# A change to a kernel

A Trainium2 kernel in raw Bass. Each change is traced through the code before it is run; then its result is given, and at the end why.

## The inputs

From the reference program:

~~~python
D_MODEL = 1024
BATCH = 1
SEQ = 128
DEPTH = 2
DEC_BATCH = 1
DEC_SEQ = 512
PAST_LEN = 128
GRID_W = 64
NORM_EPS = 1e-6
D_FF = 4 * D_MODEL
N_EVEN = (DEPTH + 1) // 2
N_ODD = DEPTH // 2
HEAD_DIM = 64
A_HEADS = 8
A_KV_HEADS = 2
A_WIDTH = A_HEADS * HEAD_DIM
A_KV_WIDTH = A_KV_HEADS * HEAD_DIM
Q_BLOCK = 128
ROPE_THETA = 10000.0
ATTN_SCALE = HEAD_DIM ** -0.5
B_HEADS = 8
B_DK = 64
B_DV = 64
B_FDIM = B_HEADS * B_DK
B_VDIM = B_HEADS * B_DV
B_CHUNK = 64
AB_SIZES = (A_WIDTH, A_KV_WIDTH, A_KV_WIDTH, B_FDIM, B_FDIM, B_FDIM, B_VDIM, B_VDIM)
AB_IN = A_WIDTH + 2 * A_KV_WIDTH + 3 * B_FDIM + 2 * B_VDIM
AB_OUT = A_WIDTH + B_VDIM
C_N = 64
C_HEADS = D_MODEL // C_N
DECAY_LORA = 64
AAA_LORA = 64
GATE_LORA = 128
LN_X_EPS = 64e-5
kernel_name = 'hybrid_dit_gqa_hgrn2_rwkv7_step'
~~~

The reference program's inputs, by name, type and shape:

~~~text
x_prompt: float32 [1, 128, 1024]
x_sample: float32 [1, 512, 1024]
cache_attn_k: float32 [1, 1, 128, 2, 64]
cache_attn_v: float32 [1, 1, 128, 2, 64]
state_hgrn_fwd: float32 [1, 1, 8, 64, 64]
state_hgrn_bwd: float32 [1, 1, 8, 64, 64]
state_rwkv_fwd: float32 [1, 1, 16, 64, 64]
state_rwkv_bwd: float32 [1, 1, 16, 64, 64]
c: float32 [1, 1024]
c_ctx: float32 [1024]
ada_w: float32 [2, 1024, 6144]
ada_b: float32 [2, 6144]
norm1_w: float32 [2, 1024]
norm2_w: float32 [2, 1024]
ab_w_in: float32 [1, 1024, 3328]
ab_w_out: float32 [1, 1024, 1024]
attn_q_norm: float32 [1, 64]
attn_k_norm: float32 [1, 64]
hgrn_lb: float32 [2, 512]
hgrn_g_norm: float32 [1, 64]
rwkv_mix: float32 [1, 6, 1024]
rwkv_wr: float32 [1, 1024, 1024]
rwkv_wk: float32 [1, 1024, 1024]
rwkv_wv: float32 [1, 1024, 1024]
rwkv_wo: float32 [1, 1024, 1024]
rwkv_w0: float32 [1, 2, 1024]
rwkv_w1: float32 [1, 2, 1024, 64]
rwkv_w2: float32 [1, 2, 64, 1024]
rwkv_a0: float32 [1, 2, 1024]
rwkv_a1: float32 [1, 2, 1024, 64]
rwkv_a2: float32 [1, 2, 64, 1024]
rwkv_g1: float32 [1, 1024, 128]
rwkv_g2: float32 [1, 128, 1024]
rwkv_k_k: float32 [1, 1024]
rwkv_k_a: float32 [1, 1024]
rwkv_r_k: float32 [1, 16, 64]
rwkv_ln_w: float32 [1, 1024]
rwkv_ln_b: float32 [1, 1024]
mlp_w1: float32 [2, 1024, 4096]
mlp_w2: float32 [2, 4096, 1024]
~~~

## The kernel

This version passes the check below. Parts that the changes do not touch are left out, as marked.

~~~python
from contextlib import ExitStack
import numpy as np
import concourse.bass as bass
from concourse import mybir
F32 = mybir.dt.float32
F32R = mybir.dt.float32r
ALU = mybir.AluOpType
ACT = mybir.ActivationFunctionType
AXX = mybir.AxisListType.X
P = 128
D = 1024
KT = D // P
NS, NP_ = 512, 128
T = NS + NP_
TT_ = T // P
# ... lines 16 to 56 left out
    both = np.stack([np.cos(ang), np.sin(ang)]).astype(np.float32)
    both = np.repeat(both, 2, axis=2)
    both = np.concatenate([both, both], axis=2)
# ... lines 60 to 65 left out
U_MIX = 42
U_S = 50
U_R, U_RK, U_RV, U_MID, U_XI = 16, 24, 32, 40, 43
# ... lines 69 to 84 left out
def program(nc, a, o):
    with ExitStack() as ctx:
# ... lines 87 to 101 left out
        PS = ctx.enter_context(nc.psum_tensor("psum", [P, 8, 512], F32))
        sems = {}
        def S(name):
            if name not in sems:
                sems[name] = ctx.enter_context(nc.semaphore(name))
            return sems[name]
# ... lines 108 to 154 left out
        for l in range(LAYERS):
            if l == 0:
                ada_stage(0)
                w = a["ab_w_in"][0]
                tm = [("tm", 0, t) for t in range(TT_)]
                add_stage("in", [(cols(w, 2304, 512), 8, 512, tm),
                                 (cols(w, 512, 256), 8, 256, [("tmk", 1, t) for t in range(TT_)] + [("cm", 0, U_K)]),
# ... lines 162 to 167 left out
                add_stage("out0", [(cols(a["ab_w_out"][0], 512 * b, 512), 8, 512, cm_tiles(4 * b, 4)) for b in range(2)])
            else:
                bl = [("lora_w1", 8, 128, cm_tiles(U_MID, 1)), ("lora_a1", 8, 128, cm_tiles(U_MID + 1, 1)),
                      (cols(a["rwkv_g1"][0], 0, 128), 8, 128, cm_tiles(U_MID + 2, 1))]
                bl += [(cols(a["rwkv_wv"][0], 512 * b, 512), 8, 512, [("tm", b, t) for t in range(TT_)]) for b in range(2)]
                for u, n in ((U_R, "rwkv_wr"), (U_RK, "rwkv_wk")):
                    bl += [(cols(a[n][0], 512 * b, 512), 8, 512, cm_tiles(u + 4 * b, 4)) for b in range(2)]
                add_stage("proj", bl)
                add_stage("out1", [(cols(a["rwkv_wo"][0], 512 * b, 512), 8, 512, cm_tiles(4 * b, 4)) for b in range(2)])
        first_block, first_tile, tiles_upto, nb, nt = {}, {}, [0], 0, 0
        for name in order:
            first_block[name], first_tile[name] = nb, nt
# ... lines 180 to 184 left out
        def loaded(b):
            if b == first_block["out1"]:
                return S("out1_loaded")
            return S(f"apart_loaded{b % 2}" if apart(b) else f"ring_loaded{b % 2}")
        def slot(b, kt, n):
            s = 28 * T + (b % 2) * SLOT if apart(b) else RING + (b % 2) * SLOT
            if b == first_block["out1"]:
                s = U_XI * T
            return flat(s, kt * n).rearrange("p (k n) -> p k n", k=kt)
        loads = [0, 0]
        loaded_at = {}
        def load_blocks(sp, name, after=lambda i: None, skip=0):
            for i, (w, kt, n, _) in enumerate(stages[name]):
# ... lines 198 to 202 left out
                dst = slot(b, kt, n)
                if w in ("lora_w1", "lora_a1"):
                    src = a["rwkv_w1" if w == "lora_w1" else "rwkv_a1"][0]
                    parts = [(dst[:, :, 64 * d:64 * d + 64], src[d].rearrange("(k p) n -> p k n", p=P)) for d in range(2)]
                else:
                    parts = [(dst, w)]
                for x, y in parts:
                    sp.dma_start(x, y).then_inc(loaded(b), 16)
                after(i)
        per = [0, 0]
        b = 0
        for name in order:
            for blk in stages[name]:
                if apart(b) or b == first_block["out1"]:
                    loaded_at[b] = 16
                else:
                    per[b % 2] += 2 if isinstance(blk[0], str) else 1
                    loaded_at[b] = 16 * per[b % 2]
                b += 1
        def fast_step(n, k, operands):
            wh, wl, xh, xl = operands
            for term, (wx, xx) in enumerate(((wh, xh), (wh, xl), (wl, xh))):
                for g in range(2):
# ... lines 226 to 236 stand in the diff
                b = first_block[name] + i
                pe.wait_ge(loaded(b), loaded_at[b])
                w = slot(b, kt, cn)
                for kind, j, _x in tiles:
# ... lines 241 to 247 stand in the diff
                        if n in fast_of:
                            wh, wl, xh, xl, x0 = fast_operands(name, n)
                            if k == 0:
                                pe.wait_ge(S("fast_low"), fast_of[n] + 1)
                            if x0 is not None:
                                pe.wait_ge(S("fast_x"), x0 + k + 1)
                            last = fast_step(n, k, (wh, wl, xh, xl))
                        elif kind == "cm":
                            lw = w[:, k, 128 * j:128 * j + 128]
                            mm(PS[:, pb, 0:NS], lw, act(i, k)[:, 0:NS], **se)
                            last = mm(PS[:, pb + 1, 0:NP_], lw, act(i, k)[:, NS:T], **se)
                        elif kind == "tm":
                            last = mm(PS[:, pb, 0:cn], act(i, k)[:, 128 * _x:128 * _x + 128], w[:, k, :], **se)
                        else:
                            last = mm(PS[:, pb, 0:128], act(i, k)[:, 128 * _x:128 * _x + 128], w[:, k, 128:256], **se)
                    last.then_inc(S("tile_product"), 1)
                    after(n)
                    n += 1
        def tile_list(name):
            n = first_tile[name]
            for i, (_, kt, cn, tiles) in enumerate(stages[name]):
                for t in tiles:
                    yield n, i, t
                    n += 1
        FAST = ('in', 'out0', 'proj', 'out1')
        fast_of, fast_n, fast_first = {}, [], {}
        for name in FAST:
            fast_first[name] = len(fast_n)
            for n, i, (kind, _j, _x) in tile_list(name):
                if kind == "cm" and stages[name][i][2] > 128:
                    fast_of[n] = len(fast_n)
                    fast_n.append((n, i, _j))
        def rounded(name, offset, k, n):
            return in_arena(name, offset, [P, k, n], F32R)[:, :, :]
        def pieces(name, offsets):
            return [rounded(f"{name}_w{q}", off, KT, P) for q, off in enumerate(offsets)]
        IN_W = pieces("in", (60 * T, 60 * T + 1024))
        IN_T = rounded("in_t", U_S * T, 2, T)
        IN_H, IN_L = rounded("in_h", U_H * T, KT, T), rounded("in_l", 42 * T, KT, T)
# ... lines 287 to 296 stand in the diff
        PROJ_H = [rounded(f"proj_h{q}", (U_XI + 8 * q) * T, KT, T) for q in range(2)]
        PROJ_L = [rounded("proj_l0", U_RK * T, KT, T), rounded("proj_l1", U_H * T, KT, T)]
        fast_x0, x0 = {}, 0
        for name in FAST:
            fast_x0[name] = x0
            x0 += 2 * KT if name == "proj" else KT
        def fast_operands(name, n):
            q = fast_of[n] - fast_first[name]
            x0 = fast_x0[name] if q == 0 else None
            wl = fast_low_in_place(n)
            if name == "in":
                return IN_W[q % 2], wl, lambda k: IN_H[:, k, :], lambda k: IN_L[:, k, :], x0
            if name == "proj":
                half = q // 8
# ... lines 311 to 317 stand in the diff
        def fast_low_in_place(n):
            _n, i, j = fast_n[fast_of[n]]
            name = next(x for x in FAST if first_tile[x] <= n < first_tile[x] + sum(len(b[3]) for b in stages[x]))
            b = first_block[name] + i
            x = LOW_OUT1 if b == first_block["out1"] else (LOW_RING if stages[name][i][2] == 512 else LOW_RING2)[b % 2]
            return x[:, :, 128 * j:128 * j + 128]
        def fast_raw(f):
            n, i, j = fast_n[f]
            name = next(x for x in FAST if first_tile[x] <= n < first_tile[x] + sum(len(b[3]) for b in stages[x]))
            b = first_block[name] + i
            return name, n, b, slot(b, KT, stages[name][i][2])[:, :, 128 * j:128 * j + 128]
# ... lines 329 to 335 stand in the diff
            name, n, _b, raw = fast_raw(f)
            w = fast_operands(name, n)
            dve.wait_ge(S("fast_high"), f + 1)
            V.tensor_tensor(w[1], raw, w[0], ALU.subtract).then_inc(S("fast_low"), 1)
        def tile_at(name, n):
            return next(t for m, _i, t in tile_list(name) if m == n)
        AROW = flat(U_S * T, 1024).rearrange("p (s n) -> p s n", s=2)
        def late(l, b):
            return l == 1 or b >= ADA_FIRST
        LATE = [(0, b) for b in range(ADA_FIRST, 12)] + [(1, b) for b in range(12)]
        AROWS = [AROW, flat((U_S + 12) * T, 1024).rearrange("p (s n) -> p s n", s=2)]
        def ada_bank(l, b):
            return 4 if late(l, b) else 6 + b % 2
        def ada_rows_pe(pe, l, b):
            i = first_block["ada1"] + LATE.index((l, b)) if late(l, b) else first_block["ada0"] + b
            pe.wait_ge(loaded(i), loaded_at[i])
            w = slot(i, 8, 512)
            if late(l, b):
                pe.wait_ge(S("ada_cols"), 12 * l + b)
            elif b >= 2:
# ... lines 356 to 366 left out
        def ada_act(act, l, b):
            act.wait_ge(S("tile_product"), (first_tile["ada1"] + LATE.index((l, b)) if late(l, b) else first_tile["ada0"] + b) + 1)
# ... lines 369 to 481 left out
        WHI = in_arena("weights_high", M_WH, [P, 2, WB], F32R)[:, :, :]
        WLO = in_arena("weights_low", M_WL, [P, 2, WB], F32R)[:, :, :]
# ... lines 484 to 486 left out
        def block_of(w, kt):
            return w.rearrange("p (k n) -> p k n", k=kt)
# ... lines 489 to 534 left out
        def mlp_sp(sp, l):
            for n, (grp, kind, b) in enumerate(BLOCKS):
                g = NBLK * l + n
                if l == 1 and n == 1:
                    sp.wait_ge(S("tile_product"), first_tile["out1"] + 2)
# ... lines 540 to 554 left out
        def mlp_pe(pe, l):
            def up(grp, b):
                g = NBLK * l + 8 * grp + b
                wh, wl = (tiles_of(x, g) for x in (WHI, WLO))
                if grp == 0 and b == 0:
                    pe.wait_ge(S("first_low"), l + 1)
                    for j, k in FIRST_STEPS:
                        if j == 0:
                            pe.wait_ge(S("norm_split"), KT * l + k + 1)
                        elif k == 0:
# ... lines 565 to 574 left out
                for j in range(2):
# ... lines 576 to 580 left out
                    for k in range(KT):
                        for term, (w, x) in enumerate(((wh, NH), (wh, NL), (wl, NH))):
# ... lines 583 to 586 left out
            def down(grp):
                h = 16 * group_n(l, grp)
                for i, q, k0, k1 in WALK:
                    slot_, o = Q_OF[q]
                    bank = bank_of(i, q)
                    if k0 == 0:
# ... lines 593 to 595 left out
                        elif q == 3 and i:
                            pe.wait_ge(S("down_evacuated"), added_n(l, grp, i, 5))
                        elif i == 0:
                            pe.wait_ge(S("up_evacuated"), TILES * l + 8 * grp + (7 if q in (1, 5) else 8))
                        elif i >= 2:
                            pe.wait_ge(S("down_evacuated"), added_n(l, grp, i - 2, 4))
                        elif group_n(l, grp):
# ... lines 603 to 606 left out
                    wh, wl = (slots_of(x)[:, slot_] for x in (WHI, WLO))
                    for k in range(k0, k1):
                        xh, xl = HBH[:, k, o - (o > H_B12), :], HBL[:, k, o, :]
                        for term, (w, x) in enumerate(((wh, xh), (wh, xl), (wl, xh))):
# ... lines 611 to 622 left out
        def up_high(act, l, grp, b):
# ... lines 624 to 627 left out
            elif grp:
# ... lines 629 to 640 left out
        def slot_high(act, l, grp, i, j):
            wait_loaded(act, NBLK * l + 8 * grp + 4 + i)
            if i:
                q = next(q for q, (x, _o) in Q_OF.items() if x == j)
# ... lines 645 to 824 left out
        def in_dve(dve, step):
# ... lines 826 to 830 left out
            f0 = fast_first["in"]
            fast_low(dve, f0)
            dve.wait_ge(S("in_split"), KT)
            dve.wait_ge(S("tile_product"), fast_n[f0][0])
            for k in range(KT):
                V.tensor_copy(IN_H[:, k, :], H[:, k, :]).then_inc(S("fast_x"), 1)
            n0 = first_tile["in"]
            fast_low(dve, f0 + 1)
            for n in range(n0 + 11, n0 + 31):
                i, x = n - n0, tile_at("in", n)[2]
                if i < 30:
                    fast_low(dve, fast_of[n + 1])
                if 11 <= i < 16:
                    qk_norm_dve(dve, i - 11)
                if 13 <= i < 18:
                    qk_rope_dve(dve, step, i - 13)
                if U_F <= x < U_F + 8:
                    dve.wait_ge(S("tile_evacuated"), n + 1)
                    p = (x - U_F) % 4
                    V.tensor_scalar(unit(x), unit(x), LB[:, 5, p:p + 1], LB[:, 4, p:p + 1], ALU.mult, ALU.add)
                elif i >= 23:
                    dve.wait_ge(S("gate_sigmoid"), i - 22)
                    V.tensor_tensor(in_halves(unit(x)), halves(2 * (n % 2)), in_halves(unit(U_S + n % 2)), ALU.mult).then_inc(S("tile_evacuated"), 1)
        def out_x(name, k):
            return unit((U_MIX if name == "out0" else U_R) + k)
# ... lines 856 to 861 stand in the diff
            V.tensor_tensor(OUT_L[int(name[-1])][k], out_x(name, k), OUT_H[int(name[-1])][k], ALU.subtract).then_inc(S("fast_x"), 1)
        OUT_AHEAD = {29 + k: ("x", k) for k in range(6)}
        OUT_AHEAD.update({37: ("w", 0), 38: ("w", 1), 39: ("x", 6)})
        def out_ahead_act(act, n):
            kind, k = OUT_AHEAD.get(n, (None, 0))
            if kind == "x":
                out_high(act, "out1", k)
            elif kind == "w":
                fast_high(act, fast_first["out1"] + k)
        def out_ahead_dve(dve, n):
            kind, k = OUT_AHEAD.get(n - 1, (None, 0))
            if kind == "x":
                out_low(dve, "out1", k)
            elif kind == "w":
                fast_low(dve, fast_first["out1"] + k)
        def residual_dve(dve, name, gate):
# ... lines 878 to 890 stand in the diff
                for half, g, t0, t1 in ((0, 0, 0, HN), (1, 0, HN, NS), (1, 1, NS, T)):
# ... lines 892 to 914 stand in the diff
                    second_tile_high(act, int(name[-1]))
            norm_rms(act, step, i)
        def evac_act(act, name, func, tm_dst, after=lambda n: None, gated=lambda x: False):
            first_gated = first_tile["in"] + 23
            for n, i, (kind, j, x) in tile_list(name):
                act.wait_ge(S("tile_product"), n + 1)
                pb = 2 * (n % 2)
                if gated(x) and kind == "cm":
                    if n - first_gated >= 2:
                        act.wait_ge(S("tile_evacuated"), n - 1)
                    A.activation(in_halves(unit(U_S + n % 2)), halves(pb), ACT.Sigmoid).then_inc(S("gate_sigmoid"), 1)
                    if n + 2 in fast_of and fast_raw(fast_of[n + 2])[0] == name:
                        fast_high(act, fast_of[n + 2])
                    continue
                if n in fast_of:
                    ins = A.activation(in_halves(unit(x)), halves(pb), func(x))
                elif kind == "cm":
                    ins = A.activation(unit(x), pair(pb), func(x))
                else:
                    dst, c = tm_dst(kind, j, x)
                    ins = A.activation(dst, PS[:, pb, 0:c], ACT.Copy)
                ins.then_inc(S("tile_evacuated"), 1)
                if n + 2 in fast_of and fast_raw(fast_of[n + 2])[0] == name:
                    fast_high(act, fast_of[n + 2])
                after(n)
        VA = unit(U_VA).rearrange("p (t c) -> p t c", t=TT_)
# ... lines 941 to 949 left out
        def qk_act(act, step, n):
            i = n - first_tile["in"]
# ... lines 952 to 979 left out
        def qk_pe(pe, n):
            i = n - first_tile["in"]
# ... lines 982 to 1017 left out
        ATT = [(hp, t) for hp in range(4) for t in range(TT_)]
# ... lines 1019 to 1024 left out
        def attn_pe(pe):
# ... lines 1026 to 1042 left out
            def values(m):
                hp, t = ATT[m]
                kt = keys_of(t) // 128
                pe.wait_ge(S("att_pt"), 2 * m + 2)
                if m:
                    pe.wait_ge(S("att_out"), m)
                vc = slice(64 * (hp // 2), 64 * (hp // 2) + 64)
                for j in range(kt):
                    v = VA[:, 4, vc] if t == 4 else (VA[:, j, vc] if j < 4 else CK[:, 1, vc])
                    for h, r in enumerate(HALF):
                        ins = mm(PS[r, 7, 0:128], v, PT[m % 2][:, h, 128 * j:128 * j + 128], start=j == 0, stop=j == kt - 1)
# ... lines 1054 to 1093 left out
        def attn_act(act):
# ... lines 1095 to 1108 left out
            def heads_out(m):
                hp, t = ATT[m]
                act.wait_ge(S("att_values"), m + 1)
                A.activation(unit(U_MIX + hp)[:, 128 * t:128 * t + 128], PS[:, 7, 0:128], ACT.Copy).then_inc(S("att_out"), 1)
# ... lines 1113 to 1127 left out
        VB = unit(U_VB, 4).rearrange("p u t -> p (u t)").rearrange("p (t c) -> p t c", t=TT_)
# ... lines 1129 to 1137 left out
        NH_ = 20
# ... lines 1139 to 1144 left out
        def hgrn_pe(pe):
            def scores(m):
                p, i = divmod(m, 5)
                pe.wait_ge(S("hgrn_staged"), 2 * p + 2)
# ... lines 1149 to 1157 left out
            def turned_keys(m):
# ... lines 1159 to 1165 left out
                ins.then_inc(S("hgrn_turned"), 1)
# ... lines 1167 to 1183 left out
            def outputs(m):
# ... lines 1185 to 1188 left out
                if m:
                    pe.wait_ge(S("hgrn_out"), 2 * m)
# ... lines 1191 to 1203 left out
            def norm(p):
                pe.wait_ge(S("hgrn_o_square"), p + 1)
                pe.wait_ge(S("hgrn_state"), min(5 * p + 8, NH_))
                mm(PS[:, 6, 0:NS], bd64, ON[:, 1, 0:NS])
                mm(PS[:, 7, 0:NP_], bd64, ON[:, 1, NS:T]).then_inc(S("hgrn_o_sum"), 1)
            ada_turn_pe(pe, *LATE[0])
            ada_rows_pe(pe, *LATE[1])
            scores(0)
            turned_keys(0)
            increments(0)
            for m in range(NH_):
                if m + 1 < NH_:
                    scores(m + 1)
                    if (m + 1) % 5:
                        turned_keys(m + 1)
                if ada_turn_of(m) is not None:
                    ada_turn_pe(pe, *ada_turn_of(m))
                outputs(m)
                if m + 1 < NH_ and (m + 1) % 5:
                    increments(m + 1)
                elif m + 1 < NH_:
                    turned_keys(m + 1)
                if m + 2 < NH_:
                    ada_rows_pe(pe, *LATE[m + 2])
                if m + 1 < NH_ and (m + 1) % 5 == 0:
# ... lines 1229 to 1235 stand in the diff
                    f = h_key(p, d)
                    dve.wait_ge(S("hgrn_log"), 2 * p + d + 1)
                    if p and d == 0:
                        dve.wait_ge(S("hgrn_staged"), 2 * p)
                    m = CON[:, C_SCAN:C_SCAN + T] if d == 0 else CON[:, C_SCAN + T:C_SCAN:-1]
                    x = HT[:, d, :] if d == 0 else HT[:, d, ::-1]
                    V.tensor_tensor_scan(EB[:, d, :] if d == 0 else EB[:, d, ::-1], m, x, 0.0,
                                         ALU.mult, ALU.add).then_inc(S("hgrn_cum"), 1)
                    step(V.tensor_scalar(f, f, -1.0, 1.0, ALU.mult, ALU.add))
            def scale(p, *which):
                q = unit(U_QB + p)
                if p >= 2:
                    dve.wait_ge(S("hgrn_out_psum"), 5 * (p - 1))
                for d in which:
                    dve.wait_ge(S("hgrn_decay"), 2 * p + d + 1)
                    V.tensor_copy(HDEC[:, p % 2, d, :], EB[:, d, (63 if d == 0 else 0)::64])
                    V.tensor_tensor(QDS[p % 2][:, d, :], q, EB[:, d, :], ALU.mult)
                    V.tensor_tensor(h_key(p, d), h_key(p, d), HT[:, d, :], ALU.mult).then_inc(S("hgrn_staged"), 1)
                    dve.wait_ge(S("hgrn_staged"), 2 * p + d + 1)
            def mask(m):
                dve.wait_ge(S("hgrn_scores"), m + 1)
# ... lines 1257 to 1281 left out
            def add_up(p):
                dve.wait_ge(S("hgrn_out"), 2 * 5 * (p + 1))
                V.tensor_tensor(ON[:, 0, :], OD[:, 0, :], OD[:, 1, :], ALU.add).then_inc(S("hgrn_o"), 1)
                dve.wait_ge(S("hgrn_o"), p + 1)
            def norm_gate(p):
                dve.wait_ge(S("hgrn_o_rms"), p + 1)
                step(V.scalar_tensor_tensor(ON[:, 0, :], ON[:, 0, :], PC[:, 2, R_GN:R_GN + 1], ON[:, 1, :], ALU.mult, ALU.mult))
                V.tensor_tensor(unit(U_MIX + 4 + p), ON[:, 0, :], unit(U_GB + p), ALU.mult).then_inc(S("hgrn_pair_done"), 1)
                dve.wait_ge(S("hgrn_pair_done"), p + 1)
            cumulate(0, 0, 1)
            ada_cols(dve, *LATE[0])
            scale(0, 0, 1)
            mask(0)
            states(0)
            for m in range(NH_):
                p, i = divmod(m, 5)
                if m + 1 < NH_:
                    mask(m + 1)
                if ada_turn_of(m) is not None:
                    ada_cols(dve, *ada_turn_of(m))
                if i == 0 and p:
                    add_up(p - 1)
                if i == 1 and p < 3:
                    cumulate(p + 1, 0)
                if i == 3 and p < 3:
                    scale(p + 1, 0)
                if m + 1 < NH_:
                    states(m + 1)
                if i == 1 and p < 3:
                    cumulate(p + 1, 1)
                if i == 2 and p:
# ... lines 1313 to 1322 stand in the diff
                if p:
                    act.wait_ge(S("hgrn_staged"), 2 * p)
                for d in range(2):
                    A.activation(HT[:, d, :], h_key(p, d), ACT.Ln).then_inc(S("hgrn_log"), 1)
            def decays(p, *which):
                for d in which:
                    act.wait_ge(S("hgrn_cum"), 2 * p + d + 1)
                    A.activation(HT[:, d, :], EB[:, d, :], ACT.Exp, scale=-1.0)
                    A.activation(EB[:, d, :], EB[:, d, :], ACT.Exp).then_inc(S("hgrn_decay"), 1)
            def key_rows(m):
                act.wait_ge(S("hgrn_turned"), m + 1)
                if m >= 2:
                    act.wait_ge(S("hgrn_ds"), m - 1)
                A.activation(HKT[:, m % 2, :, :].rearrange("p d c -> p (d c)"), PS[:, 2, 0:256], ACT.Copy).then_inc(S("hgrn_key_rows"), 1)
            def out(m):
                p, i = divmod(m, 5)
                act.wait_ge(S("hgrn_out_psum"), m + 1)
                if p:
                    act.wait_ge(S("hgrn_o"), p)
                for d in range(2):
                    t = tile_of(i, d)
                    A.activation(OD[:, d, 128 * t:128 * t + 128], PS[:, 3, 128 * d:128 * d + 128], ACT.Copy).then_inc(S("hgrn_out"), 1)
# ... lines 1345 to 1349 left out
                step(A.activation(ON[:, 1, :], pair(6), ACT.Ln, bias=EPSC[:, 0:1]))
                A.activation(ON[:, 1, :], ON[:, 1, :], ACT.Exp, scale=-0.5).then_inc(S("hgrn_o_rms"), 1)
            logs(0)
            ada_act(act, *LATE[0])
            decays(0, 0)
            decays(0, 1)
            ada_act(act, *LATE[1])
            key_rows(0)
            for m in range(NH_):
                p, i = divmod(m, 5)
                if m + 1 < NH_:
                    key_rows(m + 1)
                if i == 0 and p < 3:
                    logs(p + 1)
                if i == 2 and p < 3:
                    decays(p + 1, 0, 1)
                out(m)
                if m + 2 < NH_:
                    ada_act(act, *LATE[m + 2])
                if i == 0 and p:
# ... lines 1370 to 1377 stand in the diff
                    G.memset(HS[:, q, d, 8, :], 0.0).then_inc(S("hgrn_state_init"), 1)
            pool.wait_ge(S("hgrn_state_init"), 4)
            for p in range(4):
                pool.wait_ge(S("hgrn_staged"), 2 * p + 2)
                if p >= 2:
                    pool.wait_ge(S("hgrn_turned"), 5 * (p - 1))
                for d in range(2):
                    ins = G.tensor_tensor(KE[p % 2][:, d, :].rearrange("p (c x) -> p c x", c=NCH),
                                          h_key(p, d).rearrange("p (c x) -> p c x", c=NCH),
                                          HDEC[:, p % 2, d, :].unsqueeze(2).broadcast_to([P, NCH, 64]), ALU.mult)
                ins.then_inc(S("hgrn_key_end"), 1)
        def hgrn_sp(sp):
            def load(p):
                if p >= 2:
                    sp.wait_ge(S("hgrn_out_psum"), 5 * (p - 1))
                for d, n in enumerate(("state_hgrn_fwd", "state_hgrn_bwd")):
                    sp.dma_start(HS[:, p % 2, d, 0, :], a[n][0, 0, 2 * p:2 * p + 2].rearrange("h k v -> (h k) v"))\
                        .then_inc(S(f"hgrn_state_load{p % 2}"), 16)
            def final(p):
                sp.wait_ge(S("hgrn_state"), 5 * (p + 1))
# ... lines 1398 to 1405 left out
            load_blocks(sp, "out0")
            final(3)
        spans = [[U_H * T, (U_H + 8) * T], [(U_XI + 8) * T, AHEAD], [AHEAD + 1088, ARENA]]
# ... lines 1409 to 1425 left out
        UV = [take(512).rearrange("p (s j v) -> p s j v", s=2, j=4) for _ in range(2)]
        XV = [take(256).rearrange("p (s h v) -> p s h v", s=2, h=2) for _ in range(2)]
        XS = take(128).rearrange("p (d v) -> p d v", d=2)
        S2 = take(128).rearrange("p (d v) -> p d v", d=2)
        YD = [take(T) for _ in range(2)]
        BN = [take(T) for _ in range(2)]
        SWS, BCS, ADS, KKA = (flat((U_XI + 2 * x) * T, 2 * T) for x in range(4))
        SW, BC, AD = ([x[:, 0:T], x[:, T:2 * T]] for x in (SWS, BCS, ADS))
        KKN, (SQ, RT) = flat(AHEAD, T), (KKA[:, 0:T], KKA[:, T:2 * T])
        YS = take(T)
        STL = flat(AHEAD + T, 128).rearrange("p (d k) -> p d k", d=2)
        STO = take(128)
        LW = flat(AHEAD + T + 128, 256).rearrange("p (w c) -> p w c", w=2)
        G2 = take(256).rearrange("p (s c) -> p s c", s=2)
        pe_at = AHEAD + T + 384
        PE_ = flat(pe_at, 40).rearrange("p (s d c) -> p s d c", s=2, d=2)
        QD, A1, A2, DD = blocks4(2), blocks4(2), blocks4(3), blocks4(2)
        QO, TTs = ([blocks4(), blocks4()] for _ in range(2))
        P1, P3, IQ, IQ8, NT, Y1, Y2 = (blocks4() for _ in range(7))
        KB = [take(1024).rearrange("p (h d w x) -> p h d w x", h=2, d=2, w=2) for _ in range(2)]
        BTs = [take(512).rearrange("p (h d w x) -> p h d w x", h=2, d=2, w=2) for _ in range(2)]
        R, K = unit(U_R, 8), unit(U_RK, 8)
        RV = unit(U_RV, 8).rearrange("p u t -> p (u t)").rearrange("p (t c) -> p t c", t=TT_)
# ... lines 1449 to 1451 left out
        def stage_of_block(i):
            return next(s for s, (_, b0, b1) in enumerate(MIXES) if b0 <= i < b1)
        def proj_tiles_upto(s):
            return first_tile["proj"] + sum(len(b[3]) for b in stages["proj"][:MIXES[s][2]])
# ... lines 1456 to 1477 left out
        def mix_split(dve, step, s, k):
# ... lines 1479 to 1482 left out
            V.tensor_copy(PROJ_H[r][:, k, :], x).then_inc(S("fast_x"), 1)
# ... lines 1484 to 1495 left out
        def proj_dve(dve, step, cum, k_max, keys):
# ... lines 1497 to 1499 left out
            f0 = fast_first["proj"]
# ... lines 1501 to 1503 left out
            fast_low(dve, f0)
            fast_low(dve, f0 + 1)
            for k in range(KT):
                mix_dve(dve, step, 5, k)
                mix_split(dve, step, 5, k)
                if k < 6:
                    fast_low(dve, f0 + 2 + k)
            for f in range(f0 + 8, f0 + 16):
                fast_low(dve, f)
                if f == f0 + 12:
                    cum(0, 0)
                    cum(0, 1)
                elif f == f0 + 14:
# ... lines 1517 to 1528 left out
        def tiles2(x, i):
            t0, t1 = tile_of(i, 0), tile_of(i, 1)
            if x.shape[-1] == 2 * T:
                t1 += TT_
# ... lines 1533 to 1537 left out
        def slots2(at, q, i, x0, x1):
            z = [place(q, 2 * tile_of(i, d)) for d in range(2)]
            n = 128 * (NSLOT + z[1] - z[0]) + x1 - x0
            at += 128 * z[0] + x0
# ... lines 1542 to 1550 left out
        PE_ORDER = ("gate", "values", "k_sum", "mean", "B4", ("G", 2), ("s1", -1), ("final", -1), "B5", ("GR", 1), "x0", ("B1", 1), ("A1", 2), "u0",
                    "a", "bonus", "state", "prompt", "s0", ("B2", 1), "w", ("A2", 2), "x1", ("B3", 1), ("BT", 1), "u1", ("A3", 2), ("var", 1))
        DVE_ORDER = ("k_sum", "values", "B4", ("G", 2), ("s1", -1), "B5", "y_sum", "keys3", "keys0", "x0", ("GR", 1), "staging3", "staging1",
# ... lines 1554 to 1557 left out
        POOL_ORDER = (("A2", 1), ("x1", -1), ("G", 2), ("B0", 1), "x0", ("A1", 2))
        def run_iteration(n, order, tasks, side=None, aux={}):
            for entry in order:
# ... lines 1561 to 1569 left out
                elif what in aux:
# ... lines 1571 to 1573 left out
                elif what[0] in "xusy":
# ... lines 1575 to 1592 left out
        def rwkv_pe(pe):
# ... lines 1594 to 1607 left out
            def side(item):
# ... lines 1609 to 1619 left out
                elif kind == "k_sum":
                    pe.wait_ge(S("rwkv_k_square"), q + 1)
                    head_sums(SQ).then_inc(S("rwkv_k_sum"), 1)
                elif kind == "state":
# ... lines 1624 to 1627 left out
                elif kind == "final":
# ... lines 1629 to 1633 left out
                elif kind == "mean":
                    pe.wait_ge(S("rwkv_ysum"), q + 1)
                    head_sums(YS).then_inc(S("rwkv_mean"), 1)
                elif kind == "var":
                    pe.wait_ge(S("rwkv_yc_square"), q + 1)
                    head_sums(SQ2).then_inc(S("rwkv_var"), 1)
                elif kind == "gate":
                    pe.wait_ge(S("rwkv_gate_weights"), 16 * (q + 1))
                    wide(G2[:, q % 2, :], MID[:, 2, :]).then_inc(S("rwkv_gate"), 1)
                elif kind == "bonus":
                    pe.wait_ge(S("rwkv_bonus_raw"), q + 1)
                    head_sums(BN[q % 2]).then_inc(S("rwkv_bonus_psum"), 1)
                elif kind == "values":
                    for t in range(TT_):
# ... lines 1648 to 1760 left out
                for d, h, hh, c in each_dh(n, s):
                    ins = mm(PS[HALF[d], 4 + h, 64:128], TTs[n % 2][HALF[d], h, 0, hh, :], XS[HALF[d], h, :], start=False, stop=True, shared=True)
                ins.then_inc(S("rwkv_u_psum"), 1)
            def walk_s(n, s):
                k = 2 * n + s
                pe.wait_ge(S("rwkv_u"), k + 1)
                for d, h, hh, c in each_dh(n, s):
                    mm(PS[HALF[h], 4 + d, 192 + 64 * hh:256 + 64 * hh], UV[n % 2][:, s, 2 * d + h, :], KB[n % 2][:, h, d, hh, 64:128],
                       start=False, stop=True, shared=True)
                for d, h, hh, c in each_dh(n, s):
                    ins = mm(PS[HALF[h], 4 + d, 128:192], BTs[n % 2][:, h, d, hh, :], UV[n % 2][:, s, 2 * d + h, :],
                             start=False, stop=True, shared=True)
                ins.then_inc(S("rwkv_s_psum"), 1)
            yield side
            tasks = dict(G=gram, A1=squares, A2=fourths, A3=eighths, B1=diagonal, B2=off_diagonal, GR=read_keys,
                         B3=first_block, BT=turn_keys, B4=second_block, B5=third_block)
            tasks.update(x=walk_x, u=walk_u, s=walk_s)
            for n in range(-4, NB + 2):
                run_iteration(n, PE_ORDER, tasks, side)
            steps = iter(range(2 * (KT - 1)))
# ... lines 1781 to 1789 stand in the diff
            def log_exp():
                if tables[0] != "log and exp":
                    log_exp_tables()
                tables[0] = "log and exp"
            def side(item):
                kind, q = item
                if kind in LORA:
                    tables[0] = "sigmoid"
                    if q:
                        act.wait_ge(S("rwkv_bonus_raw"), q)
                        act.wait_ge(S("rwkv_staged"), 5 * q)
                    act.wait_ge(S("rwkv_lora"), 3 * q + LORA.index(kind) + 1)
                    for w in range(2) if kind == "prompt" else ("wa".index(kind),):
                        for d in range(2):
                            col = (R_W0, R_A0)[w] + 8 * d + q
                            bias = PC[:, 1, col:col + 1]
                            if kind == "prompt":
                                ins = A.activation((SW, AD)[w][d][:, NS:T], PS[:, 6 + d, NP_ * w:NP_ * w + NP_], ACT.Sigmoid, bias=bias)
                            else:
                                ins = A.activation((SW, AD)[w][d][:, 0:NS], PS[:, 6 + d, :], ACT.Sigmoid, bias=bias)
                    ins.then_inc(S("rwkv_sig"), 1)
                elif kind == "k_sum":
# ... lines 1812 to 1815 left out
                elif kind == "state":
# ... lines 1817 to 1820 left out
                elif kind == "final":
# ... lines 1822 to 1825 left out
                elif kind == "mean":
                    act.wait_ge(S("rwkv_centred"), q + 1)
                    A.activation(SQ2, K[:, q, :], ACT.Square).then_inc(S("rwkv_yc_square"), 1)
                elif kind == "bonus":
                    act.wait_ge(S("rwkv_bonus_psum"), q + 1)
                    A.activation(BN[q % 2], pair(6), ACT.Copy, scale=64.0).then_inc(S("rwkv_bonus"), 1)
                elif kind == "var":
# ... lines 1833 to 1840 left out
            def decays(q, i):
# ... lines 1842 to 1844 left out
                elif i == 4 and q >= 2:
# ... lines 1846 to 1899 left out
        def rwkv_dve(dve, step):
# ... lines 1901 to 1913 left out
            def keys(q, part):
# ... lines 1915 to 1920 left out
                elif part == 1:
# ... lines 1922 to 1924 left out
                elif part == 2:
# ... lines 1926 to 1981 left out
            def side(item):
# ... lines 1983 to 1985 left out
                elif kind == "mean":
                    dve.wait_ge(S("rwkv_mean"), q + 1)
                    V.tensor_tensor(K[:, q, :], YS, pair(6), ALU.subtract).then_inc(S("rwkv_centred"), 1)
                elif kind == "gate":
                    dve.wait_ge(S("rwkv_gate"), q + 1)
                    V.tensor_tensor(R[:, q, :], K[:, q, :], pair(6), ALU.mult).then_inc(S("rwkv_pair_done"), 1)
                elif kind == "values":
# ... lines 1993 to 2094 left out
        def rwkv_sp(sp):
            for q in range(10):
# ... lines 2097 to 2099 left out
                if q == 8:
                    sp.wait_ge(S("rwkv_staged"), 40)
                    sp.wait_ge(S("rwkv_bonus_raw"), 8)
                    b = first_block["out1"]
                    sp.dma_start(slot(b, KT, 512), stages["out1"][0][0]).then_inc(loaded(b), 16)
# ... lines 2105 to 2115 left out
        XROWS = flat(16 * T, TT_ * D).rearrange("p (t d) -> p t d", t=TT_)
# ... lines 2117 to 2121 left out
        def load_rows(sp):
            rows = [(0, R_ADAB, a["ada_b"].rearrange("l (r p) -> (l r) p", p=P), 96),
# ... lines 2124 to 2136 left out
            for w, r, src, n in rows:
# ... lines 2138 to 2142 left out
        def setup_pe(pe):
            def turn(k):
# ... lines 2145 to 2147 left out
                for t in range(TT_):
# ... lines 2149 to 2203 left out
        def first_rows_pe(pe):
            pe.wait_ge(S("down_evacuated"), added_n(1, HGROUPS - 1, 2, 4))
            for t in range(TT_):
                turn_rows(pe, 0, t)
        def first_rows_act(act):
            for t in range(TT_):
                act.wait_ge(S("rows_turned"), t + 1)
                A.activation(*turned_out(0, t), ACT.Copy).then_inc(S("rows_out"), 1)
        def out_pe(pe):
            pe.wait_ge(S("down_evacuated"), added_n(1, HGROUPS - 1, 3, 4))
            pe.wait_ge(S("rows_out"), 2)
            for t in range(TT_):
                turn_rows(pe, 1, t)
        def out_act(act):
            for t in range(0, TT_, 2):
                act.wait_ge(S("rows_turned"), TT_ + t + 1)
                A.activation(*turned_out(1, t), ACT.Copy).then_inc(S("rows_out"), 1)
        def out_dve(dve):
            for t in range(1, TT_, 2):
                dve.wait_ge(S("rows_turned"), TT_ + t + 1)
                V.tensor_copy(*turned_out(1, t)).then_inc(S("rows_out_second"), 1)
        def out_sp(sp):
            for half in range(2):
                for t in range(TT_):
                    if half == 0:
                        sp.wait_ge(S("rows_out"), t + 1)
                    elif t % 2 == 0:
                        sp.wait_ge(S("rows_out"), TT_ + t // 2 + 1)
# ... lines 2232 to 2235 left out
            sp.wait_ge(S("y_stored"), 32 * TT_)
# ... lines 2237 to 2242 left out
        def _(sp):
# ... lines 2244 to 2260 left out
            load_blocks(sp, "out1", skip=1)
# ... lines 2262 to 2267 left out
        def _(pe):
# ... lines 2269 to 2277 left out
            products(pe, "out0", lambda i, k: unit(U_MIX + k))
# ... lines 2279 to 2284 left out
            rwkv_side = next(rwkv)
# ... lines 2286 to 2289 left out
            next(rwkv)
            stage_end(pe, "pe")
            products(pe, "out1", lambda i, k: unit(U_R + k))
# ... lines 2293 to 2297 left out
        def _(dve):
            step = Steps(dve, "vector_step")
            setup_dve(dve, step)
            for b in range(ADA_FIRST):
                ada_cols(dve, 0, b)
            norm_scale(dve, 0, range(2))
            ada_dve(dve, step, 0, 0, ADA_FIRST)
            stage_end(dve, "dve")
            norm_dve(dve, 0)
            in_dve(dve, step)
            stage_end(dve, "dve")
            attn_dve(dve, step)
            stage_end(dve, "dve")
            hgrn_dve(dve, step)
            stage_end(dve, "dve")
            residual_dve(dve, "out0", 16)
            stage_end(dve, "dve")
            norm_dve(dve, 1)
            mlp_dve(dve, step, 0)
            stage_end(dve, "dve")
            V.tensor_scalar(OMM, PC[:, 1, R_MIX:R_MIX + 48], -1.0, 1.0, ALU.mult, ALU.add).then_inc(S("mix_weights"), 1)
            norm_dve(dve, 2)
            rwkv = rwkv_dve(dve, step)
# ... lines 2321 to 2326 stand in the diff
            norm_dve(dve, 3)
            mlp_dve(dve, step, 1)
            out_dve(dve)
        @block.scalar
        def _(act):
            step = Steps(act, "scalar_step")
            setup_act(act, step)
            for b in range(ADA_FIRST):
                ada_act(act, 0, b)
                if b == 1:
                    act.wait_ge(S("silu_rows"), 1)
                    norm_rms(act, step, 0)
            stage_end(act, "act")
            norm_act(act, step, 0, 0)
            evac_act(act, "in", lambda u: ACT.Sigmoid if U_F <= u < U_F + 8 else ACT.Copy,
                     lambda kind, j, t: (VB[:, t, :], 512) if kind == "tm" else (VA[:, t, :], 128),
                     lambda n: qk_act(act, step, n), lambda x: U_QB <= x < U_QB + 4 or U_GB <= x < U_GB + 4)
            stage_end(act, "act")
            attn_act(act)
            stage_end(act, "act")
            hgrn_act(act, step)
            stage_end(act, "act")
            out_splits_act(act, step, "out0")
            stage_end(act, "act")
            norm_act(act, step, 1, 1)
            mlp_act(act, step, 0)
            stage_end(act, "act")
            norm_act(act, step, 2, 0)
            scale_act(act, 0, KT - 1)
            for k in range(KT):
                scale_act(act, 1, k)
            rwkv = rwkv_act(act, step)
            rwkv_side, rwkv_square = next(rwkv)
            evac_act(act, "proj", lambda u: {U_MID: ACT.Tanh, U_MID + 2: ACT.Sigmoid}.get(u, ACT.Copy),
                     lambda kind, j, t: (RV[:, t, 512 * j:512 * j + 512], 512),
# ... lines 2362 to 2367 stand in the diff
            norm_act(act, step, 3, 1)
            mlp_act(act, step, 1)
            out_act(act)
        @block.gpsimd
        def _(pool):
            step = Steps(pool, "pool_step")
            norm_pool(pool, 0)
            for i in range(2):
                stage_end(pool, "pool")
            attn_pool(pool)
            stage_end(pool, "pool")
            hgrn_pool(pool)
            stage_end(pool, "pool")
            norm_pool(pool, 1)
            stage_end(pool, "pool")
            norm_pool(pool, 2)
            stage_end(pool, "pool")
            stage_end(pool, "pool")
            rwkv_pool(pool, step)
            stage_end(pool, "pool")
# ... lines 2388 to 2397 left out
def kernel(**inputs):
# ... lines 2399 to 2411 left out
    return tuple(r.results[0]["out_" + n] for n, _ in _OUT)
~~~

## The check

Each version is built for the chip and then run in the instruction-level simulator with its race detector on. The run must end, and the outputs must be finite and agree with the reference within bounds. A version can fail by a data race, a semaphore race, a deadlock, NaN or inf, wrong values, a read of memory that it has not written, or a refusal by the build. The simulator fills memory that was never written with NaN and refuses most reads of bytes that still belong to an earlier tile.

## Change 1, to the kernel above

~~~diff
--- before.py
+++ after.py
@@ -226,11 +226,11 @@
                     last = mm(PS[:, 2 * (n % 2) + g, 0:HN], wx[:, k, :], xx(k)[:, HN * g:HN * g + HN],
                               start=k == 0 and term == 0, stop=k == KT - 1 and term == 2)
             return last
-        def out_ahead_pe(pe, i):
-            n, k = first_tile["out1"] + i // (KT - 1), i % (KT - 1)
+        def out_ahead_pe(pe, name, i):
+            n, k = first_tile[name] + i // (KT - 1), i % (KT - 1)
             pe.wait_ge(S("fast_low"), fast_of[n] + 1)
-            pe.wait_ge(S("fast_x"), fast_x0["out1"] + k + 1)
-            fast_step(n, k, fast_operands("out1", n)[0:4])
+            pe.wait_ge(S("fast_x"), fast_x0[name] + k + 1)
+            fast_step(n, k, fast_operands(name, n)[0:4])
         def products(pe, name, act, each=None, after=lambda n: None):
             n = first_tile[name]
             for i, (_, kt, cn, tiles) in enumerate(stages[name]):
@@ -241,7 +241,7 @@
                     pb = 2 * (n % 2)
                     if n - first_tile[name] >= 2:
                         pe.wait_ge(S("tile_evacuated"), n - 1)
-                    for k in range(KT - 1 if name == "out1" and n < first_tile[name] + 2 else 0, kt):
+                    for k in range(KT - 1 if name in ("out0", "out1") and n < first_tile[name] + 2 else 0, kt):
                         if each and (kind, j, _x) == tiles[0]:
                             each(i, k)
                         se = dict(start=k == 0, stop=k == kt - 1)
@@ -287,10 +287,10 @@
         OUT_W = [pieces("mixed0", [16 * T + 1024 * q for q in range(2)]), pieces("mixed1", [8 * T + 1024 * q for q in range(2)])]
         def rows(name, *ats):
             return [rounded(f"{name}{q}{k}", at + T * k, 1, T)[:, 0, :] for q, (at, n) in enumerate(ats) for k in range(n)]
-        OUT_H = [rows("mixed0_high", (16 * T + 2048, KT)), rows("mixed1_high", (U_RK * T, KT))]
-        OUT_L = [rows("mixed0_low", (24 * T + 2048, KT)), rows("mixed1_low", (U_R * T, KT))]
+        OUT_H = [rows("mixed0_high", (20 * T, KT)), rows("mixed1_high", (U_RK * T, KT))]
+        OUT_L = [rows("mixed0_low", (U_MIX * T, KT)), rows("mixed1_low", (U_R * T, KT))]
         AHEAD = 59 * T + 2736
-        AHEAD_W = pieces("ahead1", (40 * T, AHEAD))
+        AHEAD_W = [pieces("ahead0", (30 * T, 38 * T)), pieces("ahead1", (40 * T, AHEAD))]
         PROJ_W = pieces("proj", (59 * T, 59 * T + 1024))
         OMM = flat(59 * T + 2048, 48)
         PROJ_T = rounded("proj_t", 59 * T + 2096, 1, T)
@@ -311,7 +311,7 @@
                 x0 = fast_x0[name] + KT * half if q % 8 == 0 else None
                 return PROJ_W[q % 2], wl, lambda k: PROJ_H[half][:, k, :], lambda k: PROJ_L[half][:, k, :], x0
             l = int(name[-1])
-            return (AHEAD_W if l and q < 2 else OUT_W[l])[q % 2], wl, lambda k: OUT_H[l][k], lambda k: OUT_L[l][k], x0
+            return (AHEAD_W if q < 2 else OUT_W)[l][q % 2], wl, lambda k: OUT_H[l][k], lambda k: OUT_L[l][k], x0
         LOW_RING = [rounded(f"ring_low{q}", RING + SLOT * q, KT, 512) for q in range(2)]
         LOW_RING2 = [rounded(f"ring_low_short{q}", RING + SLOT * q, KT, 256) for q in range(2)]
         LOW_OUT1 = rounded("out1_low", U_XI * T, KT, 512)
@@ -329,7 +329,7 @@
         def fast_high(act, f):
             name, n, b, raw = fast_raw(f)
             act.wait_ge(loaded(b), loaded_at[b])
-            if f - fast_first[name] >= 2:
+            if f - fast_first[name] >= (4 if name in ("out0", "out1") else 2):
                 act.wait_ge(S("tile_product"), fast_n[f - 2][0] + 1)
             A.activation(fast_operands(name, n)[0], raw, ACT.Copy).then_inc(S("fast_high"), 1)
         def fast_low(dve, f):
@@ -856,6 +856,14 @@
         def out_high(act, name, k):
             if name == "out1":
                 act.wait_ge(S("rwkv_pair_done"), k + 1)
+            elif k < 4:
+                act.wait_ge(S("att_out"), TT_ * (k + 1))
+            else:
+                act.wait_ge(S("hgrn_pair_done"), k - 3)
+            if name == "out0" and 2 <= k < 6:
+                act.wait_ge(S("hgrn_staged"), 8)
+            elif name == "out0" and k >= 6:
+                act.wait_ge(S("hgrn_turned"), 5 * (k - 5))
             A.activation(OUT_H[int(name[-1])][k], out_x(name, k), ACT.Copy).then_inc(S("out_high"), 1)
         def out_low(dve, name, k):
             dve.wait_ge(S("out_high"), KT * int(name[-1]) + k + 1)
@@ -878,13 +886,8 @@
             ADA = ADAS[:, int(name[-1]), :, :]
             X = unit(U_X, 8)
             f0 = fast_first[name]
-            if name == "out0":
-                fast_low(dve, f0)
-                for k in range(KT):
-                    out_low(dve, name, k)
-                fast_low(dve, f0 + 1)
-            else:
-                out_low(dve, name, KT - 1)
+            if name == "out1":
+                fast_low(dve, f0 + 2)
             for n, _, (_, j, m) in tile_list(name):
                 dve.wait_ge(S("tile_product"), n + 1)
                 pb = 2 * (n % 2)
@@ -892,23 +895,21 @@
                     x, c0 = X[:, m, t0:t1], t0 - HN * half
                     ins = V.scalar_tensor_tensor(x, PS[:, pb + half, c0:c0 + t1 - t0], ADA[:, gate + m, g:g + 1], x, ALU.mult, ALU.add)
                 ins.then_inc(S("tile_evacuated"), 1)
-                if fast_of[n] + 2 < f0 + 8:
+                if fast_of[n] == f0:
+                    fast_low(dve, f0 + 3)
+                elif f0 + 2 <= fast_of[n] < f0 + 6:
                     fast_low(dve, fast_of[n] + 2)
-                elif fast_of[n] + 2 == f0 + 8:
+                elif fast_of[n] == f0 + 6:
                     mlp_first_block(dve, int(name[-1]))
                     second_tile_low(dve, int(name[-1]))
         def out_splits_act(act, step, name):
             f0 = fast_first[name]
-            if name == "out0":
-                fast_high(act, f0)
-                for k in range(KT):
-                    out_high(act, name, k)
-                fast_high(act, f0 + 1)
-            else:
-                out_high(act, name, KT - 1)
+            if name == "out1":
+                fast_high(act, f0 + 2)
+            fast_high(act, f0 + 3)
             i = 1 + 2 * int(name[-1])
             for k in range(KT):
-                if k < 6:
+                if 2 <= k < 6:
                     fast_high(act, f0 + 2 + k)
                 norm_square(act, i, k, "tile_evacuated", first_tile[name] + k + 1)
                 if k == 6:
@@ -1229,7 +1230,13 @@
                     increments(m + 1)
                 if m % 5 == 1 and m > 1:
                     norm(m // 5 - 1)
+            steps = iter(range(2 * (KT - 1)))
+            pe.wait_ge(S("hgrn_out"), 2 * NH_)
+            for _ in range(2):
+                out_ahead_pe(pe, "out0", next(steps))
             norm(3)
+            for i in steps:
+                out_ahead_pe(pe, "out0", i)
         def hgrn_dve(dve, step):
             def cumulate(p, *which):
                 for d in which:
@@ -1313,10 +1320,17 @@
                     norm_gate(p - 1)
                 if i == 3 and p < 3:
                     scale(p + 1, 1)
+                if m >= 13:
+                    out_low(dve, "out0", m - 13)
+            f0 = fast_first["out0"]
             ada_dve(dve, step, 0, ADA_FIRST, 12)
+            fast_low(dve, f0)
+            add_up(3)
+            fast_low(dve, f0 + 1)
             ada_dve(dve, step, 1, 0, 12)
-            add_up(3)
             norm_gate(3)
+            out_low(dve, "out0", KT - 1)
+            fast_low(dve, f0 + 2)
         def hgrn_act(act, step):
             act.wait_ge(S("kv_stored"), 32)
             def logs(p):
@@ -1370,8 +1384,15 @@
                     square(p - 1)
                 if i == 1 and p:
                     rms(p - 1)
+                if 12 <= m < 19:
+                    out_high(act, "out0", m - 12)
+                if m == 18:
+                    fast_high(act, fast_first["out0"])
+            fast_high(act, fast_first["out0"] + 1)
             square(3)
             rms(3)
+            out_high(act, "out0", KT - 1)
+            fast_high(act, fast_first["out0"] + 2)
         def hgrn_pool(pool):
             for q in range(2):
                 for d in range(2):
@@ -1781,9 +1802,9 @@
             for item in LAST_ASIDE:
                 side(item)
                 for _ in range(2):
-                    out_ahead_pe(pe, next(steps))
+                    out_ahead_pe(pe, "out1", next(steps))
             for i in steps:
-                out_ahead_pe(pe, i)
+                out_ahead_pe(pe, "out1", i)
             yield
         def rwkv_act(act, step):
             tables = [None]
@@ -2321,6 +2342,7 @@
             proj_dve(dve, step, *next(rwkv))
             stage_end(dve, "dve")
             next(rwkv)
+            out_low(dve, "out1", KT - 1)
             stage_end(dve, "dve")
             residual_dve(dve, "out1", 16)
             stage_end(dve, "dve")
@@ -2362,6 +2384,7 @@
                      lambda n: (proj_act(act, n), proj_act_after(rwkv_side, rwkv_square, n)))
             stage_end(act, "act")
             next(rwkv)
+            out_high(act, "out1", KT - 1)
             stage_end(act, "act")
             out_splits_act(act, step, "out1")
             stage_end(act, "act")
~~~

### Trace

1. Hunks in order.
 - `out_ahead_pe` takes a name. `products` starts at k = 7 for the first two tiles of out0 as well as out1.
 - `OUT_H[0]` moves to 20T..28T, and `OUT_L[0]` to `U_MIX * T` = 42T..50T.
 - `AHEAD_W` gains layer 0 pieces at 30T and 38T, 1024 columns (1.6T) each.
 - `fast_high` waits on `tile_product` only from the fifth weight tile of out0/out1.
 - `out_high` gets out0 waits: `att_out`, `hgrn_pair_done`, `hgrn_staged`, `hgrn_turned`.
 - `residual_dve` and `out_splits_act` lose the early splits and take f0+2, f0+3 onward.
 - hgrn PE/DVE/ACT gain ahead steps in PSUM banks 0-3.
 - rwkv passes the name; k = 7 of out1 moves before `stage_end`.

2. Do the `fast_high`/`fast_low` counts stay in order? For out0, ACT issues f0 at m == 18, f0+1 after the loop, f0+2 at the end of hgrn, f0+3 in `out_splits_act`, then k = 2..5 gives f0+4..f0+7. DVE issues f0, f0+1, f0+2 in hgrn. In `residual_dve`, f0+3 comes after tile f0, tile f0+1 adds nothing, and f0+2..f0+5 give f0+4..f0+7. Tile f0+6 calls `mlp_first_block`. For out1, f0 and f0+1 come from `OUT_AHEAD`, f0+2 from the head of `residual_dve`, and the rest alike. Each index occurs once, ascending.

3. Does the weaker `fast_high` wait lose a buffer? f0, f0+1 use `AHEAD_W[l]`; f0+2, f0+3 use `OUT_W[l]`; f0+4 is the first to reuse a piece and waits for the product of f0+2. The threshold 4 matches.

4. `fast_x` counts: `fast_x0` gives in 0, out0 8, proj 16, out1 32. `out_low` for out0 runs k = 0..6 at m = 13..19, then k = 7 after `norm_gate(3)`: 9 to 16. PE waits `fast_x0[name] + k + 1`, so 9 at k = 0 and 15 at k = 6; `products` waits 16 at k = 7 through `x0`. Tile 1 has no `x0` but follows on the same PE. `out_high` is 1..8 for out0, 9..16 for out1.

5. Deadlock in the loop? ACT at m = 12 issues `out_high` 0; DVE takes it at m = 13. ACT at m = 14 waits `hgrn_staged` 8 for k = 2. The eighth increment is `scale(3, 1)` at DVE m = 13, needing `hgrn_decay` 8 from ACT m = 12 and `hgrn_out_psum` 10. At m = 18, k = 6 waits `hgrn_pair_done` 3, from `norm_gate(2)` at DVE m = 17, whose `rms(2)` is at ACT m = 16. Each producer is earlier.

6. Deadlock in the tail? PE waits `hgrn_out` 40, then `fast_low` f0 and `fast_x` 9, 10. DVE gives `fast_low(f0)` before `add_up(3)`; that needs `fast_high` f0 from ACT m = 18, which needs the out0 load. `norm(3)` follows two steps, needing `square(3)`, needing `hgrn_o` 4. ACT runs `fast_high` f0+1 before `square(3)`. `norm_gate(3)` then opens `out_high` 7. No cycle. The load's own slot wait is left out; ada1 products it could depend on are consumed by ACT at m = 17.

7. PSUM: `fast_step` writes banks `2 * (n % 2) + g`, so 0..3, while hgrn uses 2 for turned keys and 3 for outputs. A same-bank, same-quadrant access by two engines at once is an error by the Trainium skill's PSUM page. The wait `hgrn_out` 40 comes after ACT's last reads of banks 2 and 3. `fast_low(f0)` is queued on DVE after the final mask, states and ada_cols reads, and completes in that FIFO. `norm` stays on 6 and 7. Closed by those two waits. The two tiles use separate bank pairs, each with `start` only at k == 0 and term 0, so no flag clears another's sum.

8. Is 30T..31.6T dead at m == 18? `U_MIX` is 42, and the unit numbers are left out. The waits match a layout with the gated queries at 22..25, forget keys at 26..33 (index `p + 4 d`, from `(x - U_F) % 4`), values at 34..37, gates at 38..41. Then 30, 31 are second-direction keys of pairs 0 and 1, turned by count 10; ACT has already waited past that in `key_rows(19)`. If 28T is an apart slot for ada1, `ada_act` of the last late block at m = 17 already waited for its product. Either reading closes it.

9. Is 38T..39.6T dead when f0+1 is written? Gates of pairs 0 and 1 would be read by DVE through `norm_gate(0)` and `norm_gate(1)`. ACT's `out_high` for k = 4 and k = 5 waits `hgrn_pair_done` 1 and 2 first, at m = 16 and 17, so both reads are done.

10. `OUT_H[0]`: k = 2..5 at 22..25 follow `hgrn_staged` 8, after the last `q` read in `scale`. k = 6, 7 at 26, 27 wait `hgrn_turned` 5 and 10, when scores and the Pool products of pairs 0 and 1 are over. k = 0, 1 at 20, 21 have only `att_out`; they suit the attention key and value units, whose stores ACT awaited with `kv_stored` 32. Could HT or other hgrn scratch lie there? The addresses are left out; nothing printed places any there.

11. `OUT_L[0]` writes over its own source. It is an aligned elementwise subtract after `out_high` has read it, and no later out0 product reads the mix for fast tiles. f0+2 at 16T comes after `hgrn_pair_done` 4, past all scores, turns and norms; only `final(3)`'s DMA source could matter, and its address is not printed.

12. MLP prefetch: `mlp_sp` waits for out1's second tile only with `l == 1`. Layer 0 now has live pieces at 30T, 38T and 42T..50T in the out0 stage. Whether block 1 lands there is not shown (its address and the start of the sp stage are left out). This stays the open risk.

13. out1's k = 7 before `stage_end`: `out_high` waits `rwkv_pair_done` 8, after the gate read K; `out_low` waits `out_high` 16. PE's ahead steps stop at k = 6. f0+2 at 8T is written after `stage_end`, when rwkv scratch is finished. Operands stay SBUF F32R views as in layer 1, legal for ACT, DVE and PE.

14. Weighing: counts, banks and queue order agree everywhere that is printed. The riskiest new access is the bank 0-3 accumulation in the hgrn tail, closed by `pe.wait_ge(S("hgrn_out"), 2 * NH_)` with the `fast_low` wait. Behind it stand the unprinted addresses at 20T, 38T and 42T, where a data race would be the failure. A pass is forecast.

Verdict before the run: it passes the check (chance of passing: 71 in 100).

### Result

The version passed the check. It also gave the right result on a Trainium2 chip.

## Why change 1 passed

A near version failed with a data race:

~~~text
PsumBankConflict: PSUM bank conflict (core 0): PE WRITE(psum) and the earlier Activation READ(psum) both use PSUM bank 3, partitions 0-31, and nothing orders them: the earlier instruction is Activation instruction #322 and engine PE is only synchronized with Activation instructions through #320.
Prior Instruction I-27144 : ACT Activation out=[dt.float32@arena_49_set+36992:[[49792, 128], [1, 128]]] in=[dt.float32@psum_set+1664:[[4096, 128], [1, 128]], 0, 1, 0] func=ActivationFunctionType.Copy  update:S[hgrn_out]++1
[cut]
~~~

From that version to this one:

~~~diff
--- before.py
+++ after.py
@@ -1232,4 +1232,5 @@
                     norm(m // 5 - 1)
             steps = iter(range(2 * (KT - 1)))
+            pe.wait_ge(S("hgrn_out"), 2 * NH_)
             for _ in range(2):
                 out_ahead_pe(pe, "out0", next(steps))
~~~

The easiest place to break is the start of out0's products on PE while ACT still reads bank 3. `fast_step` writes `PS[:, 2 * (n % 2) + g, 0:HN]`; hgrn's `out(m)` reads `PS[:, 3, 128 * d:128 * d + 128]`.

Without the added line, the first two ahead steps wait only on `fast_low` and `fast_x`. Through DVE, the latest ACT instruction these cover is `fast_high(act, fast_first["out0"])` at m == 18. ACT's next two activations are `out(19)` for d = 0 and d = 1. That fits the near version's message: PE synchronized through #320, the conflicting read being #322, which increments `hgrn_out`. Its address, `psum_set+1664`, is 3 * 512 + 128, the d = 1 half of bank 3. The conflict so early also makes it likely that out0's first tile has odd `n`, giving banks 2 and 3.

`pe.wait_ge(S("hgrn_out"), 2 * NH_)` asks for 40 increments. ACT makes two per m over 20 values of m, so 40 includes both reads of `out(19)`. The deciding rule is the Trainium skill's PSUM page: two engines must not access one bank and quadrant at once. The message applies it to bank 3, partitions 0-31. The chip run also gave the right result.

The trace in hindsight. The forecast was right. Step 7 decided it: it named banks 0 to 3, ACT's reads of bank 3 and the `hgrn_out` wait of 40, and the near version's message confirms that closure. The recounts agree: `fast_x` 9 to 16, `hgrn_staged` 8 at m = 13, `hgrn_pair_done` 3 at m = 17. Steps 8, 10 and 12 rested on left-out addresses, and step 6 on a left-out load wait; step 8's unit layout was a guess. The pass settles for the checker that no race arises at 20T, 30T, 38T or 42T and no deadlock in the tail; the addresses themselves remain unprinted.

To carry over. When matmuls are moved ahead into the tail of a stage, find the last instruction of each engine that their data waits really cover, and check that it comes after that engine's final access to the same PSUM banks.
